# A change to a kernel

A Trainium2 kernel in raw Bass. Each change is traced through the code before it is run; then its result is given, and at the end why.

## The inputs

From the reference program:

~~~python
D_MODEL = 1024
BATCH = 1
SEQ = 512
DEPTH = 2
PLE_DIM = 256
MLA_HEADS = 8
MLA_NOPE = 64
MLA_ROPE = 32
MLA_V = 64
MLA_QK = MLA_NOPE + MLA_ROPE
MLA_Q_LORA = 384
MLA_KV_LORA = 128
ROPE_THETA = 10000.0
Q_BLOCK = 128
FNET_GROUPS = 4
GQA_Q_HEADS = 8
GQA_KV_HEADS = 2
GQA_GROUP = GQA_Q_HEADS // GQA_KV_HEADS
GQA_HEAD_DIM = 64
WINDOW = 128
WIN_BLOCK = 128
FFN_DIM = -(-8 * D_MODEL // (3 * 256)) * 256
RMS_EPS = 1e-6
IN_SPLITS = (MLA_Q_LORA, MLA_KV_LORA, MLA_ROPE,
             GQA_Q_HEADS * GQA_HEAD_DIM, GQA_KV_HEADS * GQA_HEAD_DIM, GQA_KV_HEADS * GQA_HEAD_DIM,
             D_MODEL, D_MODEL, D_MODEL)
IN_COLS = sum(IN_SPLITS)
HEAD_DIM = 64
A_HEADS = 8
B_HEADS = 4
DILATED_CONFIGS = ((128, 1), (512, 4), (2048, 16))
MAX_WINDOW = 2048
A_WIDTH = A_HEADS * HEAD_DIM
B_QK_WIDTH = B_HEADS * 2 * HEAD_DIM
B_V_WIDTH = B_HEADS * 2 * HEAD_DIM
ATTN_IN = 3 * A_WIDTH + 2 * B_QK_WIDTH + B_V_WIDTH
ATTN_OUT = A_WIDTH + B_V_WIDTH
LRU_WIDTH = D_MODEL
def setup_inputs(seed=0):
    out = dict(first_inputs(seed))
    for name, value in second_inputs(seed + 1).items():
        if name != "x":
            out[name + "_2"] = value
    return out
def setup_inputs(seed=0):
    import zlib
    import numpy as np
    out = dict(_drawn_inputs(seed))
    spreads = {}
    factors = {'mla_q_norm': 4.023,
     'gqa_sink': 5.316,
     'attn_norm_2': 6.695,
     'a_q_norm_2': 8.0,
     'a_k_norm_2': 8.0,
     'b_q_norm_2': 8.0,
     'b_k_norm_2': 8.0,
     'b_sub_norm_2': 8.0,
     'b_lam_q1_2': 7.848,
     'b_lam_k1_2': 8.0,
     'rec_norm_2': 8.0,
     'rec_conv_b_2': 5.307,
     'rec_gate_a_b_2': 58.297,
     'rec_gate_x_b_2': 56.971,
     'ffn_norm_2': 5.825,
     'ffn_conv_b_2': 8.0}
    for name, (base, spread) in spreads.items():
        noise = np.random.default_rng([zlib.crc32(name.encode()), seed]).standard_normal(out[name].shape)
        drawn = base * np.exp(spread * noise) if base else spread * noise
        out[name] = __import__('jax').numpy.asarray(drawn.astype(out[name].dtype))
    for name, factor in factors.items():
        out[name] = (out[name] * factor).astype(out[name].dtype)
    return out
~~~

## The kernel

This version passes the check below. Parts that the changes do not touch are left out, as marked.

~~~python
from contextlib import ExitStack
import numpy as np
import concourse.bass as bass
from concourse import mybir
P = 128
SEQ = 512
ST = SEQ // P
DM = 1024
DT = DM // P
LAYERS = 2
FFN1 = 2816
FT1 = FFN1 // P
FFN2 = 3 * DM
FT2 = FFN2 // P
MLA_H, MLA_QK, MLA_NOPE, MLA_ROPE, MLA_V = 8, 96, 64, 32, 64
# ... lines 16 to 27 left out
FGROUP = 256
# ... lines 29 to 43 left out
SLOTS = 4
BLOCKS = 8
AHEAD = 3
BANKS = 4
LAG = 3
# ... lines 49 to 56 left out
    at, n = {}, 0
# ... lines 58 to 67 left out
    for name, tiles in names:
        at[name] = n
# ... lines 70 to 72 left out
def unit_list():
# ... lines 74 to 77 left out
    def gates_and_branch(name, l, rows, gate, tiles=range(DT)):
# ... lines 79 to 104 left out
    def conv_ffn(l):
# ... lines 106 to 130 left out
class Stage:
    def __init__(self, kind, reps, units, tiles, per, *, u0, t0, base, rb=None, width=0, where=None, src=None, dst=None,
                 gain=None, n=0, stat=False, y=None, gy=None, t=0, made=None, kt=0, first=False, last=False, op=0, mode=None,
                 heads=0, comps=1, out=None, l=0, proj=None, rope=None, qk=None, att=None, norm=None, taps=0, ahead=None, put_off=False):
        self.kind, self.reps, self.units, self.tiles, self.per = kind, reps, units, tiles, per
        self.u0, self.t0, self.base = u0, t0, base
        self.rb, self.width, self.where = rb, width, where
        self.src, self.dst, self.gain, self.n, self.stat = src, dst, gain, n, stat
        self.y, self.gy, self.t, self.made, self.kt = y, gy, t, made, kt
# ... lines 140 to 146 stand in the diff
        return self.u0 + r * self.units + j
    def bank(self, k):
        if self.kind in HOSTS:
            k %= BANKS - 1
        return (self.t0 + k) % BANKS
    def use(self, k, r=0):
        if self.kind in HOSTS:
            n = BANKS - 1
            return (self.t0 + k % n) // BANKS + k // n
        return (self.t0 + k) // BANKS + r * (self.tiles // BANKS)
# ... lines 157 to 161 left out
def plan():
    steps, count = [], {}
    at = [0, 0]
    def add(kind, reps=1, units=0, tiles=0, per=(), **opt):
        st = Stage(kind, reps, units, tiles, dict(per), u0=at[0], t0=at[1], base=dict(count), **opt)
        at[0] += reps * units
        at[1] += reps * tiles
        for k, v in st.per.items():
            count[k] = count.get(k, 0) + reps * v
        steps.append(st)
        return st
    def norm(rb, width, where="now", ahead=None):
        per = {k: 1 for k in ("norm_summed", "mean_square_ready", "factors_ready")}
# ... lines 175 to 178 left out
        return add("norm", per=per, rb=rb, width=width, where=where, ahead=None if ahead is None else early(ahead))
    def early(k):
        EARLY.add(at[0] + k)
        return at[0] + k
    def operand(src, dst, gain, n, stat, y=None, gy=None, t=0, made=None, ahead=None):
        per = {"operand_hi_ready": n, "operand_ready": n}
# ... lines 185 to 195 stand in the diff
            per |= {"operand_hi_ready": 2, "operand_ready": 2}
        return add("branch", reps, 4, 4, per, kt=kt, src=src, first=first, last=last, op=op, norm=norms, t=t)
    def out_y(src, kt, y, op=None):
        n, op = -(-kt // BLOCKS), need(kt) if op is None else op
        add("zero", per={"sum_cleared": 1})
        return add("out_y", 2, 4 * n, 4, {"square_added": 4}, kt=kt, src=src, y=y, op=op, put_off=True)
    def residual(src, kt, gain):
        n, op = -(-kt // BLOCKS), need(kt)
        per = {}
# ... lines 205 to 211 left out
        per = {k: n for k in ("scores_ready", "exp_ready", "probs_ready", "probs_turned", "turned_copied")}
# ... lines 213 to 219 left out
    tables = add("tables1", per={"table_stepped": 16, "table_looked_up": 9})
    start = add("init", tiles=DT, per={"rows_turned": DT, "dft_hi_ready": 1, "dft_lo_ready": 1})
    for l in range(LAYERS):
        if l == 0:
# ... lines 224 to 233 stand in the diff
        attention("gqa", GQA_H // 2, "OC", l=l, proj=pr, made=fb)
        fb.tables = tables
        need_oc = need(GQA_H // 2)
        fb.cq = cq
        operand("CQ", "CQ", f"mla_q_norm{l}", QT, False, made=pr)
# ... lines 239 to 241 left out
        fb.proj.begun = True
        rp = add("rope", tiles=1, per={"rope_rotated": 1, "cos_applied": 1, "rope_added": 1, "rope_keys_doubled": 1, "rope_keys_spread": 1}, proj=pr)
        heads = add("mla_heads", units=5, tiles=20, per={"part_multiplied": 4 + 11, "rope_scaled": 1}, op=need_cq, made=cq)
        bm = add("branch_mla", units=2 * (DT - 2), tiles=16, per={"gate_ready": DT - 2, "product_ready": DT - 2}, kt=GQA_H // 2, src="OC", op=need_oc, t=2)
        attention("mla", MLA_H // 2, "OA", l=l, rope=rp, made=bm)
        bm.att.qk = heads
        branch(MLA_H // 2, "OA", False, True)
# ... lines 249 to 260 stand in the diff
        add("ple_in", tiles=2, per={"ple_turned": 2, "operand_hi_ready": 2, "operand_ready": 2}, made=load)
        out_y("F1", FT1, "YH", op)
        first = add("ple_first", units=1, tiles=4, per={"ple_projected": 3}, op=need(2), put_off=True)
# ... lines 264 to 275 stand in the diff
    diff = attention("banded", DIL_H // 2 + DIFF_H, "O2", l=0, qk=qk)
    sub = add("sub_norm", att=diff, per={"out_square_ready": 4, "out_squares_summed": 1, "out_mean_ready": 1, "out_factors_ready": 1, "out_factors_spread": 4, "out_scaled": 4, "operand_hi_ready": 4, "operand_ready": 4}, ahead=early(3))
    sub.res = residual("O2", DT, "ffn_norm_20")
    sub.res.halves = True
    def conv_ffn(l, gain):
# ... lines 281 to 290 left out
        per={"conv_begun": DT, "conv_tap_added": 3 * DT, "part_multiplied": 14, "gate_ready": DT, "decay_ready": DT, "tanh_ready": DT, "decay_squared": DT, "decay_rest_ready": DT, "root_ready": DT,
             "gated_input_ready": DT, "scan_input_ready": DT, "scan_done": DT, "product_ready": DT, "operand_hi_ready": 2 * DT, "operand_ready": 2 * DT},
# ... lines 293 to 298 left out
def build(nc, wall, wnyq, xin, pin, posi, posc, cols, consts, gmask, dft, dftc, dil, lamv, out_):
    with ExitStack() as ctx:
# ... lines 301 to 312 left out
        X = place("X", [P, DT, SEQ])
        h_at = base[0]
        HH, HL = place("HH", [P, DT, SEQ], F32R), place("HL", [P, DT, SEQ], F32R)
        YH = place("YH", [P, DT, SEQ], at=h_at + 16 * KB)
# ... lines 317 to 319 left out
        WLO = place("WLO", [P, SLOTS, BLOCKS * P], F32R, at=w_at)
        WHI = place("WHI", [P, SLOTS, BLOCKS * P], F32R)
# ... lines 322 to 329 left out
        RC = {k: place(f"RC{k}", [P, 16]) for k in "XYQK"}
# ... lines 331 to 348 left out
        def work(name, shape, at, dt=F32):
# ... lines 350 to 356 left out
        OBH, OBL = work("OBH", [P, DT, UH], 53, F32R), work("OBL", [P, DT, UH], 61.5, F32R)
        WF, WN, NY = work("WF", [P, FOLDED, 2 * FGROUPS * P], 70), work("WN", [P, DM], 78), work("NY", [P, UH], 82)
        MG = work("MG", [P, DT, SEQ], 84)
# ... lines 360 to 364 left out
        CQH, CQL = work("CQH", [P, 4, SEQ], 28, F32R), work("CQL", [P, 4, SEQ], 36, F32R)
        QA, KA, VA = work("QA", [P, MLA_H, SEQ], 10), work("KA", [P, MLA_H, SEQ], 44), work("VA", [P, ST, SEQ], 0)
        OCH, OCL = work("OCH", [P, 4, SEQ], 60, F32R), work("OCL", [P, 4, SEQ], 68, F32R)
        OAH, OAL = work("OAH", [P, 4, SEQ], 60, F32R), work("OAL", [P, 4, SEQ], 68, F32R)
        MGH, MGL = work("MGH", [P, DT, SEQ], 28, F32R), work("MGL", [P, DT, SEQ], 44, F32R)
        F1H, F1L = work("F1H", [P, FT1, SEQ], 0, F32R), work("F1L", [P, FT1, SEQ], 44, F32R)
        POH, POL, PROWS = work("POH", [P, 2, SEQ], 92, F32R), work("POL", [P, 2, SEQ], 96, F32R), work("PROWS", [P, ST, PLE], 88)
        YP = work("YP", [P, DT, SEQ], 16)
# ... lines 373 to 383 left out
        pair = {"H": (HH, HL), "OB": (OBH, OBL), "OC": (OCH, OCL), "OA": (OAH, OAL), "MG": (MGH, MGL), "CQ": (CQH, CQL),
                "F1": (F1H, F1L), "O2": (O2H, O2L), "F2": (F2H, F2L), "RO": (ROH, ROL)}
        source = {"X": X, "CQ": CQ, "YH": YH, "YP": YP}
        RB = {"X": RBX, "Q": RBQ, "K": RBK}
# ... lines 388 to 394 stand in the diff
        bank_free = [sem(f"bank_free{b}") for b in range(BANKS)]
        x_in = [sem(f"x_in{h}") for h in range(2)]
        const_in = sem("const_in")
        ld, pos_in, turn_in = sem("ld"), sem("pos_in"), sem("turn_in")
        cst = sem("cst")
        S = {}
# ... lines 401 to 404 left out
        for st in STEPS:
            for name in st.per:
                sig(name)
        def repeat(e, st, body, peel=0):
# ... lines 409 to 418 left out
        def col(name, t=0):
            c = COL[name] + t
            return COLS[:, c:c + 1] if isinstance(c, int) else COLS[:, bass.ds(c, 1)]
# ... lines 422 to 429 left out
        def probs_at(st, q, c=None):
# ... lines 431 to 451 left out
        def half(h, n=HD):
            return slice((h % 2) * n, (h % 2) * n + n)
        def placed(i):
            return i // 2 + 1, (i + 1) // 2
        def qk_bank(st, i):
# ... lines 457 to 464 stand in the diff
        def _(sp):
            rows = xin.rearrange("o (s p) d -> p (o s) d", p=P)
            for h in range(2):
                cut = slice(h * SEQ, (h + 1) * SEQ)
                sp.dma_start(XROWS[:, :, cut], rows[:, :, cut]).then_inc(x_in[h], 16)
# ... lines 470 to 473 left out
            for part in range(2):
                sp.dma_start(TDRAW[:, part, :], dftc[part]).then_inc(turn_in, 16)
            left = (NU - SLOTS) // SLOTS
            with sp.Fori(0, left) as i:
                for s in range(SLOTS):
                    sp.wait_ge(unit_used, i * SLOTS + s + 1)
                    sp.dma_start(WRAW[:, s, :], wall[bass.ds((i + 1) * SLOTS + s, 1)].rearrange("o p n -> (o p) n"))\
                      .then_inc(raw[s], 16)
            for u in range(SLOTS + left * SLOTS, NU):
                sp.wait_ge(unit_used, u - SLOTS + 1)
                sp.dma_start(WRAW[:, u % SLOTS, :], wall[u]).then_inc(raw[u % SLOTS], 16)
        @block.tensor
        def _(pe):
            def weights(u):
                pe.wait_ge(wt_lo, u + 1)
# ... lines 489 to 492 left out
            def tile(st, j, k, r, src, kt, k0=0, ready=None, start=True, stop=True):
# ... lines 494 to 497 left out
                hi, lo = src
                for i in range(kt):
                    if ready is not None:
                        pe.wait_ge(S["operand_ready"], ready + k0 + i + 1)
# ... lines 502 to 507 left out
            def norm_sum(st):
                if st.at("factor_rows_ready", 0) > 0:
                    pe.wait_ge(S["factor_rows_ready"], st.at("factor_rows_ready", 0))
                pe.wait_ge(S["square_added"], st.at("square_added", 0))
# ... lines 512 to 596 left out
                        tile_part(st, 2 * n, 3 * n, pair["H"], DT, 0, 2)
# ... lines 598 to 600 left out
                        tile_part(st, 2 * n, 3 * n, pair["H"], DT, 2, DT)
# ... lines 602 to 604 left out
                        tile_part(after, 0, 0, pair["H"], DT, 0, 3)
                        cq_sums(st.cq, att)
                    elif q == 2 * DT + 1:
                        tile_part(after, 0, 0, pair["H"], DT, 3, DT)
# ... lines 609 to 628 left out
                                tile(st, j, j, r, pair["H"], DT)
# ... lines 630 to 640 left out
                    tile(st, j, j, 0, pair["H"], DT)
# ... lines 642 to 646 left out
            def mla_heads(st):
                hi, lo = pair["CQ"]
# ... lines 649 to 670 left out
                for t in range(ST):
                    pe.wait_ge(bank_free[st.bank(k)], st.use(k))
                    at = slice(t * P, (t + 1) * P)
                    whi = WHI[:, s, :].rearrange("p (h c) -> p h c", c=P)[:, :, MLA_NOPE:P]
                    wlo = WLO[:, s, :].rearrange("p (h c) -> p h c", c=P)[:, :, MLA_NOPE:P]
# ... lines 676 to 680 left out
            def rope(st):
                pr = st.proj
# ... lines 683 to 686 left out
            def score_operands(st, g, c, t):
                a, b = spans(st.mode, t)
                at, ks, rows = slice(t * P, (t + 1) * P), slice(a * P, b * P), half(c)
# ... lines 690 to 778 left out
            def branch_mla(st):
                att = st.att
                attention_ready(att)
                pe.wait_ge(S["operand_ready"], st.op + st.kt)
# ... lines 783 to 791 left out
                        tile_part(st, 2 * r, 2 * r, pair["H"], DT, 4 * part_, 4 * part_ + 4)
# ... lines 793 to 805 left out
            def part(st, j, k, src, i, start, stop):
                s = st.unit(j) % SLOTS
                return three(ps[st.bank(k)][:, :], (slice(None), s, slice(i * P, i * P + P)), src[0][:, i, :], src[1][:, i, :],
                             start, stop)
# ... lines 810 to 824 stand in the diff
                mm.then_inc(unit_used, 1)
                if st.norm is not None:
                    norm_sum(st.norm)
                opened(st, 3)
# ... lines 829 to 835 left out
                    tile(st, j, j, 0, pair["H"], DT, ready=st.op if j == 0 else None)
# ... lines 837 to 840 left out
            def opening_fast(st):
                for j in range(2):
                    opened(st, j)
                for i in range(DT):
                    pe.wait_ge(S["operand_ready"], st.op + i + 1)
# ... lines 846 to 849 left out
                    for j in range(2):
                        mm = part(st, j, j, pair["H"], i, i == 0, i == DT - 1)
                        if i == DT - 1:
                            mm.then_inc(unit_used, 1)
                for j in range(2, 4):
                    tile(st, j, j, 0, pair["H"], DT)
# ... lines 856 to 862 stand in the diff
                repeat(pe, st, body, 1)
            def qkv(st):
                def body(r):
                    first = isinstance(r, int) and r == 0 and st.norm is not None
                    for m in range(st.units // 2):
# ... lines 868 to 878 stand in the diff
                                pe.wait_ge(bank_free[st.bank(k)], st.use(k, r))
                            o = ps[st.bank(k)][:, (s % 2) * 2 * P:(s % 2 + 1) * 2 * P].rearrange("p (a c) -> p a c", a=2)
                            for t in range(DT):
                                at = slice(s * P, (s + 1) * P)
                                whi, wlo = (w[:, s0:s0 + 2, t * P:(t + 1) * P] for w in (WHI, WLO))
                                pe.matmul(o, HH[:, t, at], whi, start=t == 0, stop=False)
                                pe.matmul(o, HH[:, t, at], wlo, start=False, stop=False)
                                mm = pe.matmul(o, HL[:, t, at], whi, start=False, stop=t == DT - 1)
                            if s == 1:
# ... lines 888 to 907 stand in the diff
                f = QK_ORDER[i]
                if i >= 8:
                    pe.wait_ge(S["placed_by_act"], placed(i - 8)[0])
                    pe.wait_ge(S["placed_by_dve"], placed(i - 8)[1])
# ... lines 912 to 922 left out
            def half_tile(st, j, part_):
                if part_ == 0:
                    opened(st, j)
                for i in range(4 * part_, 4 * part_ + 4):
                    pe.wait_ge(S["operand_ready"], st.op + i + 1)
# ... lines 928 to 956 left out
            def ple_rows(st, j, k0, m):
# ... lines 958 to 962 left out
                mm.then_inc(unit_used if m == 3 else S["ple_projected"], 1)
            def ple_first(st):
                pe.wait_ge(S["operand_ready"], st.op + 2)
# ... lines 966 to 972 left out
            def ple(st):
# ... lines 974 to 978 left out
                    tile(st, j, j + 3, 0, pair["H"], DT)
            def recurrent(st):
                def gates(j, k0, n0):
                    weights(st.unit(j))
                    sl = st.unit(j) % SLOTS
                    for m in range(4):
                        pe.wait_ge(S["operand_ready"], st.at("operand_ready", n0 + m + 1))
                        for g in range(2):
# ... lines 987 to 989 left out
                            three(ps[st.bank(k)][:, :], (slice(None), sl, slice(c, c + P)), XRH[:, n0 + m, :], XRL[:, n0 + m, :],
                                  True, True).then_inc(S["part_multiplied"] if 2 * m + g < 7 else unit_used, 1)
                opening_fast(st)
                tile(st, 4, 4, 0, pair["H"], DT)
                gates(5, 5, 0)
                for j in range(6, 11):
                    tile(st, j, j + 7, 0, pair["H"], DT)
                gates(11, 18, 4)
                for j in range(12, 18):
                    tile(st, j, j + 14, 0, pair["H"], DT)
# ... lines 1000 to 1018 left out
        def _(act):
            def split_early(n):
                s = n % SLOTS
                act.wait_ge(raw[s], 16 * (n // SLOTS + 1))
                act.activation(WHI[:, s, :], WRAW[:, s, :], ACT.Copy).then_inc(wt_hi, 1)
            def split_of(st, j, r=0):
# ... lines 1025 to 1028 left out
                if isinstance(r, int) and n + r * st.units in FOLDS:
                    f = FOLDS[n + r * st.units]
                    act.wait_ge(S["weights_folded"], 2 * f + 2)
                    act.activation(WHI[:, s, :], WF[:, f % FOLDED, :], ACT.Copy).then_inc(wt_hi, 1)
                    return
                act.wait_ge(raw[s], 16 * (n // SLOTS + 1) + r * (16 * (st.units // SLOTS)) if st.units % SLOTS == 0
                            else 16 * (n // SLOTS + 1))
                act.activation(WHI[:, s, :], WRAW[:, s, :], ACT.Copy).then_inc(wt_hi, 1)
            def square(st, src, i, r=0, done="square_ready", slot=None):
                if st.at("square_added", i - 1) > 0:
                    act.wait_ge(S["square_added"], st.at("square_added", i - 1, r))
                act.activation(SQ[:, i % 2 if slot is None else slot, :], src, ACT.Square)\
                   .then_inc(S[done] if isinstance(done, str) else done, 1)
# ... lines 1042 to 1045 left out
            def turns(st):
                act.wait_ge(turn_in, 16 * TURN_LOADS)
                act.activation(TDH[:, :, :], TDRAW[:, :, :], ACT.Copy).then_inc(S["dft_hi_ready"], 1)
# ... lines 1049 to 1054 left out
                act.wait_ge(S["table_stepped"], st.at("table_stepped", 11))
                act.activation(SIN[:, :], ANG[:, :], ACT.Sin).then_inc(S["table_looked_up"], 1)
                act.activation(TURN[:, :], ANG[:, :], ACT.Abs).then_inc(S["table_looked_up"], 1)
            def cosines(st):
                act.wait_ge(S["table_stepped"], st.at("table_stepped", 12))
                act.activation(COS[0:MLA_QK, :], TURN[0:MLA_QK, :], ACT.Sin).then_inc(S["table_looked_up"], 1)
                act.activation(COS[MLA_QK:P, :], ANG[MLA_QK:P, :], ACT.Sin).then_inc(S["table_looked_up"], 1)
            def operand(st):
                src, (hi, lo) = source[st.src], pair[st.dst]
                if st.made is not None and st.made.kind == "proj":
                    for k in range(4):
# ... lines 1066 to 1079 stand in the diff
                    for i in range(st.n):
                        square(st, src[:, i, :], i)
            def norm(st):
                if st.ahead is not None:
                    split_early(st.ahead)
                if st.where == "columns":
# ... lines 1086 to 1089 left out
                act.activation(RB[st.rb][:, :], stat_ps[:, :], ACT.Copy).then_inc(S["factor_rows_ready"], 1)
            def fourier(st):
                for part in range(2):
                    act.dma_start(DFT[:, part, :, :], dft[part].rearrange("(s p) n -> p s n", p=P)).then_inc(S["dft_loaded"], 16)
                act.wait_ge(S["nyquist_cleared"], st.at("nyquist_cleared", 2))
                act.dma_start(WN[0:FGROUPS, :], wnyq[st.l]).then_inc(S["nyquist_loaded"], 16)
                for k in range(2 * ST):
                    pair_, s = k // ST, k % ST
                    act.wait_ge(S["channels_transformed"], st.at("channels_transformed", k + 1))
                    act.activation(PG[:, s, 2 * pair_:2 * pair_ + 2, :], ps[st.bank(k)][:, :].rearrange("p (g n) -> p g n", g=2),
                                   ACT.Copy, scale=RC["X"][:, s:s + 1]).then_inc(bank_free[st.bank(k)], 1)
                for i in range(2 * FGROUPS):
                    k = COLS_EVEN + i
                    act.wait_ge(S["tokens_transformed"], st.at("tokens_transformed", i + 1))
                    act.activation(OBH[:, i, :], ps[st.bank(k)][:, 0:UH], ACT.Copy).then_inc(S["operand_hi_ready"], 1)
                k = NYQUIST
                act.wait_ge(S["tokens_transformed"], st.at("tokens_transformed", 9))
                act.activation(NY[0:FGROUPS, :], ps[st.bank(k)][0:FGROUPS, 0:UH], ACT.Copy).then_inc(bank_free[st.bank(k)], 1)
            def fourier_branch(st):
                att = st.att
                for q in range(att.heads * ST + DEPTH + 1):
# ... lines 1111 to 1119 left out
                    if n < DT and not odd:
                        act.wait_ge(bank_free[st.bank(3 * n)], st.use(3 * n) + 1)
                        act.activation(GT[:, :], GT[:, :], ACT.Tanh, scale=0.5).then_inc(S["gate_ready"], 1)
                    elif n < DT:
# ... lines 1124 to 1127 left out
                        act.activation(TM[:, n % 2, 0:UH], ps[st.bank(k)][:, 0:UH], ACT.Copy, scale=0.5).then_inc(bank_free[st.bank(k)], 1)
                heads_hi(att, unit_used, st.unit(2 * DT - 1) + 1)
                act.wait_ge(wt_lo, FOLD_UNITS[DT * st.l + DT - 1] + 1)
                for k, bank in ((0, 5), (1, 4)):
                    act.wait_ge(S["cq_spread"], st.cq.at("cq_spread", k + 1))
                    act.activation((RBQ, RBK)[k][:, :], ps[bank][:, :], ACT.Copy).then_inc(S["cq_rows_ready"], 1)
# ... lines 1134 to 1140 left out
            def heads_hi(att, done, at):
                act.wait_ge(done, at)
                for g in range(att.heads):
# ... lines 1144 to 1148 left out
                    act.activation(pair[att.out][0][:, g, :], x, ACT.Copy).then_inc(S["operand_hi_ready"], 1)
# ... lines 1150 to 1211 left out
            def exponentials(st, q):
# ... lines 1213 to 1219 left out
                for c in range(2):
                    p = probs_at(st, q, c)
                    x, w_, scale = {"mla": (score_bank(st, q, c), w, MLA_QK ** -0.5), "gqa": (p, w + 1, 1.0)}.get(mode, (p, w, 1.0))
# ... lines 1223 to 1266 left out
                            act.activation(tile_of(t, HH), tile_of(t, X), ACT.Copy, scale=col(st.gain, t)).then_inc(S["operand_hi_ready"], 1)
                            act.activation(SQ[:, k % 2, :], tile_of(t, X), ACT.Square).then_inc(S["square_ready"], 1)
# ... lines 1269 to 1272 left out
            def swiglu(st):
                def body(r):
                    first = isinstance(r, int) and r == 0
# ... lines 1276 to 1283 left out
                            act.activation(tile_of(r * 2 + j // 2, F1H), TM[:, j // 2, :], ACT.Copy).then_inc(S["operand_hi_ready"], 1)
# ... lines 1285 to 1303 left out
            def ple(st):
# ... lines 1305 to 1330 left out
            def qkv(st):
                def body(r):
                    for m in range(st.units // 2):
                        split_of(st, 2 * m, r)
                        for s in range(ST):
# ... lines 1336 to 1342 left out
                            a = act.activation(dst, ps[st.bank(k)][:, (s % 2) * 2 * P:(s % 2 + 1) * 2 * P], ACT.Copy,
                                               scale=RC["X"][:, s:s + 1])
# ... lines 1345 to 1378 left out
            def conv_ffn(st):
# ... lines 1380 to 1389 left out
                            act.activation(tile_of(r * 2 + j // 2, F2H), SG[:, j, :], ACT.Copy).then_inc(S["operand_hi_ready"], 1)
# ... lines 1391 to 1489 left out
            does = dict(init=init, operand=operand, norm=norm, fourier=fourier, fourier_branch=fourier_branch, branch=branch, branch_mla=branch_mla, proj=proj, mla_heads=mla_heads,
                        rope=rope, attention=attention, out_y=out_y, residual=residual, swiglu=swiglu, ple_load=ple_load, ple_in=ple_in, ple_first=ple_first,
                        ple=ple, tables2_load=tables2_load, tables2=tables2, qkv=qkv, qk_norm=qk_norm, sub_norm=sub_norm, conv_ffn=conv_ffn,
# ... lines 1493 to 1497 left out
        def _(dve):
            def init(st):
# ... lines 1500 to 1502 left out
                for t in range(DT):
                    dve.wait_ge(S["rows_turned"], st.at("rows_turned", t + 1))
                    dve.tensor_copy(X[:, t, :], ps[st.bank(t)][:, :]).then_inc(bank_free[st.bank(t)], 1)
                dve.wait_ge(ld, 16)
            def turns(st):
                dve.wait_ge(S["dft_hi_ready"], st.at("dft_hi_ready", 1))
                dve.tensor_tensor(TDL[:, :, :], TDRAW[:, :, :], TDH[:, :, :].bitcast(F32), ALU.subtract).then_inc(S["dft_lo_ready"], 1)
# ... lines 1510 to 1540 left out
            def operand(st):
                src, (hi, lo) = source[st.src], pair[st.dst]
                if st.y:
                    dve.wait_ge(S["factors_spread"], st.at("factors_spread", 0))
# ... lines 1545 to 1565 stand in the diff
                        dve.wait_ge(S["square_ready"], st.at("square_ready", i + 1))
                        add_square(st, i, 0, i % 2)
            def norm(st):
                dve.wait_ge(S["norm_summed"], st.at("norm_summed", 1))
                if st.at("factor_rows_ready", 0) > 0:
                    dve.wait_ge(S["factor_rows_ready"], st.at("factor_rows_ready", 0))
                dve.tensor_scalar(VAR[:, 0:ST], stat_ps[:, 0:ST], 1.0 / st.width, EPS, ALU.mult, ALU.add).then_inc(S["mean_square_ready"], 1)
            def zero(st):
                dve.memset(ACC[:, :], 0.0).then_inc(S["sum_cleared"], 1)
            def add_square(st, k, r, slot):
                dve.wait_ge(S["square_added"], st.at("square_added", k, r))
                dve.wait_ge(S["sum_cleared"], st.at("sum_cleared", 1 if first_of(st) else 0))
                dve.tensor_tensor(ACC[:, :], ACC[:, :], SQ[:, slot, :], ALU.add).then_inc(S["square_added"], 1)
            def remainder(st, dst, src, k, r, gain=None):
                hi, lo = dst
                dve.wait_ge(S["operand_hi_ready"], st.at("operand_hi_ready", k, r))
                if gain is None:
                    dve.tensor_tensor(lo, src, hi.bitcast(F32), ALU.subtract).then_inc(S["operand_ready"], 1)
                else:
                    dve.scalar_tensor_tensor(lo, src, gain, hi.bitcast(F32), ALU.mult, ALU.subtract).then_inc(S["operand_ready"], 1)
# ... lines 1586 to 1589 left out
            def fold(n):
                f, s, half_ = FOLDS[n], n % SLOTS, FGROUPS * P
                dve.wait_ge(raw[s], 16 * (n // SLOTS + 1))
# ... lines 1593 to 1597 left out
            def fourier(st):
                for i in range(2 * FGROUPS):
                    k = COLS_EVEN + i
                    dve.wait_ge(S["operand_hi_ready"], st.at("operand_hi_ready", i + 1))
                    dve.tensor_tensor(OBL[:, i, :], ps[st.bank(k)][:, 0:UH], OBH[:, i, :].bitcast(F32), ALU.subtract)\
                       .then_inc(bank_free[st.bank(k)], 1)
            def fourier_branch(st):
# ... lines 1605 to 1607 left out
                for q in range(att.heads * ST + DEPTH + 1):
# ... lines 1609 to 1614 left out
                    if 1 <= n <= DT and not odd:
                        dve.wait_ge(S["gate_ready"], st.at("gate_ready", n))
                        dve.wait_ge(S["unfolded"], st.at("unfolded", n))
                        dve.wait_ge(bank_free[st.bank(3 * n - 2)], st.use(3 * n - 2) + 1)
                        dve.scalar_tensor_tensor(MG[:, n - 1, :], GT[:, :], 1.0, MG[:, n - 1, :], ALU.add, ALU.mult).then_inc(S["product_ready"], 1)
                    if q == 2 * DT:
                        dve.wait_ge(S["cq_summed"], st.cq.at("cq_summed", 1))
# ... lines 1622 to 1624 left out
                    if n < DT and not odd:
                        fold_of(st, 2 * n)
                        dve.wait_ge(unit_used, st.unit(2 * n) + 1)
                        if n:
                            dve.wait_ge(S["product_ready"], st.at("product_ready", n))
# ... lines 1630 to 1643 left out
            def heads_lo(att, split, uses):
                hi, lo = pair[att.out]
# ... lines 1646 to 1664 left out
                        dve.scalar_tensor_tensor(MG[:, t, :], TM[:, 0, :], 0.5, MG[:, t, :], ALU.mult, ALU.add).then_inc(S["product_ready"], 1)
# ... lines 1666 to 1696 left out
                        dve.tensor_tensor(tile_of(t, MG), tile_of(t, MG), TM[:, j // 2, :], ALU.add).then_inc(S["product_ready"], 1)
# ... lines 1698 to 1836 left out
            def swiglu(st):
# ... lines 1838 to 1848 left out
                        dve.tensor_tensor(TM[:, k, :], TM[:, k, :], SG[:, k, :], ALU.mult).then_inc(S["product_ready"], 1)
# ... lines 1850 to 1854 left out
                    dve.tensor_tensor(POL[:, t, :], ps[st.bank(t)][:, :], POH[:, t, :].bitcast(F32), ALU.subtract).then_inc(S["operand_ready"], 1)
                    dve.wait_ge(S["operand_ready"], st.at("operand_ready", t + 1))
                    dve.engine_nop().then_inc(bank_free[st.bank(t)], 1)
            def ple(st):
# ... lines 1859 to 1861 left out
                for n in range(DT):
                    gate, k = (n, n) if n < 4 else (n + 1, n + 4)
                    dve.wait_ge(bank_free[st.bank(k)], st.use(k) + 1)
                    rows = (st.made, n) if n < 4 else (st, n)
                    dve.wait_ge(bank_free[rows[0].bank(rows[1])], rows[0].use(rows[1]) + 1)
                    dve.tensor_tensor(YP[:, n, :], YP[:, n, :], SG[:, n % 4, :], ALU.mult).then_inc(S["product_ready"], 1)
# ... lines 1868 to 1908 left out
            def qkv(st):
# ... lines 1910 to 1953 left out
            def conv_ffn(st):
# ... lines 1955 to 1966 left out
                            dve.tensor_tensor(SG[:, j, :], conv_ps[j][:, :], SG[:, j - 1, :], ALU.mult).then_inc(S["product_ready"], 1)
# ... lines 1968 to 2004 left out
                    dve.tensor_tensor(GG[:, n, :], GG[:, n, :], RT[:, n, :], ALU.mult).then_inc(S["product_ready"], 1)
# ... lines 2006 to 2055 left out
            does = dict(init=init, operand=operand, norm=norm, zero=zero, fourier=fourier, fourier_branch=fourier_branch, branch=branch, branch_mla=branch_mla, proj=proj,
                        mla_heads=mla_heads, rope=rope, attention=attention, out_y=out_y, residual=residual, swiglu=swiglu,
                        ple_in=ple_in, ple=ple, tables2=tables2, qkv=qkv, qk_norm=qk_norm, sub_norm=sub_norm, zero_u=zero_u,
                        conv_ffn=conv_ffn, recurrent=recurrent)
# ... lines 2060 to 2063 left out
        def _(pool):
            def remainder_of(st, j, r=0):
# ... lines 2066 to 2074 left out
                pool.tensor_tensor(WLO[:, s, :], whole, WHI[:, s, :].bitcast(F32), ALU.subtract).then_inc(wt_lo, 1)
# ... lines 2076 to 2084 left out
            def units(st):
# ... lines 2086 to 2090 left out
                repeat(pool, st, body, st.reps if last or st.put_off else 1)
            def operand(st):
                src, (hi, lo) = source[st.src], pair[st.dst]
                if st.stat and not first_of(st):
# ... lines 2095 to 2107 stand in the diff
                            pool.wait_ge(S["square_added"], st.at("square_added", i))
                        pool.tensor_tensor(ACC[:, :], ACC[:, :], SQ[:, i % 2, :], ALU.add).then_inc(S["square_added"], 1)
                    if i in st.ahead:
                        remainder_early(st.ahead[i])
# ... lines 2112 to 2152 left out
            def fourier_branch(st):
                att = st.att
                pool.wait_ge(S["table_stepped"], st.tables.at("table_stepped", 16))
# ... lines 2156 to 2158 left out
                for q in range(att.heads * ST + 1):
# ... lines 2160 to 2163 left out
                    if q in (3, 4):
                        pool.wait_ge(S["cq_square_ready"], st.cq.at("cq_square_ready", q - 1))
                        if q == 4:
                            pool.wait_ge(S["cq_square_added"], st.cq.at("cq_square_added", 1))
# ... lines 2168 to 2170 left out
                pool.wait_ge(S["cq_mean_ready"], st.cq.at("cq_mean_ready", 2))
# ... lines 2172 to 2204 left out
    for n, (name, layer, r0, rows, c0, cols) in enumerate(UNITS):
# ... lines 2206 to 2237 left out
def tables():
# ... lines 2239 to 2253 left out
    scale = 1.0 / np.sqrt(SEQ * FGROUP)
# ... lines 2255 to 2280 left out
~~~

## The check

Each version is built for the chip and then run in the instruction-level simulator with its race detector on. The run must end, and the outputs must be finite and agree with the reference within bounds. A version can fail by a data race, a semaphore race, a deadlock, NaN or inf, wrong values, a read of memory that it has not written, or a refusal by the build. The simulator fills memory that was never written with NaN and refuses most reads of bytes that still belong to an earlier tile.

## Change 1, to the kernel above

~~~diff
--- before.py
+++ after.py
@@ -140,7 +140,7 @@
         self.first, self.last, self.op, self.mode, self.heads, self.comps = first, last, op, mode, heads, comps
         self.out, self.l, self.proj, self.rope, self.qk, self.att = out, l, proj, rope, qk, att
         self.norm, self.taps, self.ahead, self.put_off = norm, taps, ahead, put_off
-        self.tables, self.halves, self.begun, self.cq = None, False, False, None
+        self.tables, self.halves, self.begun, self.cq, self.op_hi = None, False, False, None, 0
     def at(self, signal, k, r=0):
         return self.base.get(signal, 0) + r * self.per.get(signal, 0) + k
     def unit(self, j, r=0):
@@ -185,11 +185,13 @@
         if stat:
             per |= {"square_ready": n, "sum_cleared": 1, "square_added": n}
         if y:
-            per |= {"update_ready": n, "residual_updated": n}
+            per |= {"update_ready": n, "residual_updated": n, "residual_kept": n}
         return add("operand", per=per, src=src, dst=dst, gain=gain, n=n, stat=stat, y=y, gy=gy, t=t, made=made,
                    ahead={k: early(v) if v >= AHEAD else v for k, v in (ahead or {}).items()})
     def need(kt):
         return count["operand_ready"] - kt
+    def need_hi(kt):
+        return count["operand_hi_ready"] - kt
     def branch(kt, src, first, last, op=None, norms=(), reps=4, t=0):
         op, per = need(kt) if op is None else op, {"gate_ready": 2} | ({} if first else {"product_ready": 2})
         if last:
@@ -224,10 +226,11 @@
             operand("X", "H", "norm_mix_pre0", DT, True, made=start, ahead={3: 0, 5: 1, 6: 2, 7: 3})
         else:
             operand("X", "H", f"norm_mix_pre{l}", DT, True, y="YP", gy=f"norm_ple{l - 1}", ahead={1: 3})
-        op = need(DT)
+        op, op_hi = need(DT), need_hi(DT)
         n = norm("X", DM, "inner", ahead=4)
         pr = add("proj", units=11, tiles=12, per={"keys_copied": 4, "values_turned": 1}, op=op, norm=n, made=start if l == 0 else None)
         pr.tables = tables if l == 0 else None
+        pr.op_hi = op_hi
         f = add("fourier", tiles=2 * ST + 2 * FGROUPS + 1, per={"channels_transformed": 8, "tokens_transformed": 9, "operand_hi_ready": 8, "dft_loaded": 32, "nyquist_cleared": 2, "nyquist_loaded": 16}, op=op, made=start, l=l)
         cq = add("cq_norms", per={"cq_square_ready": QT + 1, "cq_square_added": QT - 1, "cq_summed": 1, "cq_mean_ready": 2, "cq_factors_ready": 1, "cq_spread": 2, "cq_rows_ready": 2}, proj=pr)
         fb = add("fourier_branch", units=2 * DT, tiles=4 * DT, per={"weights_folded": 2 * DT, "gate_ready": DT, "unfolded": DT, "product_ready": DT}, made=f)
@@ -249,12 +252,12 @@
         out_y("MG", DT, "YH")
         norm("Y", DM)
         operand("X", "H", f"norm_ffn_pre{l}", DT, True, y="YH", gy=f"norm_mix_post{l}", ahead={1: 3})
-        op = need(DT)
+        op, op_hi = need(DT), need_hi(DT)
         n = norm("X", DM, "inner", ahead=4)
         load = add("ple_load", per={"ple_loaded": 16}, l=l)
         if l == LAYERS - 1:
             tables2 = add("tables2_load", per={"tables_loaded": 32})
-        add("swiglu", FT1 // 2, 4, 4, {"gate_ready": 2, "product_ready": 2, "operand_hi_ready": 2, "operand_ready": 2}, op=op, norm=n)
+        add("swiglu", FT1 // 2, 4, 4, {"gate_ready": 2, "product_ready": 2, "operand_hi_ready": 2, "operand_ready": 2}, op=op, norm=n).op_hi = op_hi
         op = need(FT1)
         if l == LAYERS - 1:
             add("tables2", per={"tables_stepped": 7, "table_exps_ready": 2, "decay_abs_ready": 1, "decay_stepped": LP_STEPS + 1}, made=tables2)
@@ -264,12 +267,14 @@
         first.norm = norm("Y", DM, "woven")
         operand("X", "H", None, DT, False, y="YH", gy=f"norm_ffn_post{l}", ahead={1: 3})
         add("zero", per={"sum_cleared": 1})
-        add("ple", units=9, tiles=12, per={"ple_projected": 3, "product_ready": DT, "square_ready": DT, "square_added": DT}, op=need(DT), made=first, put_off=True)
+        op_hi = need_hi(DT)
+        add("ple", units=9, tiles=12, per={"ple_projected": 3, "product_ready": DT, "square_ready": DT, "square_added": DT}, op=need(DT), made=first,
+            put_off=True).op_hi = op_hi
         norm("Y", DM)
     operand("X", "H", "attn_norm_20", DT, True, y="YP", gy=f"norm_ple{LAYERS - 1}", ahead={1: 3})
-    op = need(DT)
+    op, op_hi = need(DT), need_hi(DT)
     n = norm("X", DM, "columns")
-    add("qkv", 4, 4, 4, {"part_multiplied": 2}, op=op, norm=n)
+    add("qkv", 4, 4, 4, {"part_multiplied": 2}, op=op, norm=n).op_hi = op_hi
     v = add("qkv", 1, 8, 8, {"part_multiplied": 4, "qk_square_ready": 16, "qk_square_summed": 16, "qk_factors_stepped": 3, "qk_normed": 16}, n=8, op=op)
     qk = add("qk_norm", per={"qk_turned": 16, "placed_by_act": 8, "placed_by_dve": 8}, made=v)
     v.qk = qk
@@ -388,7 +393,7 @@
         ps = [ctx.enter_context(nc.psum_tensor(f"ps{b}", [P, SEQ], F32)) for b in range(8)]
         turn_ps, stat_ps = ps[6:8], ps[7]
         conv_ps = ps[4:8]
-        update_ps = ps[4:6]
+        update_ps = ps[4:7]
         raw = [sem(f"raw{s}") for s in range(SLOTS)]
         wt_hi, wt_lo = sem("wt_hi"), sem("wt_lo")
         unit_used = sem("unit_used")
@@ -457,8 +462,6 @@
             return ps[4 + i % 8] if i % 8 < 4 else ps[st.bank(i % 8 - 4)]
         def first_of(st):
             return st.made is not None and st.made.kind == "init"
-        def on_pool(st, i):
-            return st.y is not None and not st.gain and i % 2 == 1
         ROWS, COLS_EVEN, COLS_ODD, NYQUIST = 0, 2 * ST, 2 * ST + FGROUPS, 2 * ST + 2 * FGROUPS
         block = ctx.enter_context(nc.Block())
         @block.sync
@@ -810,15 +813,27 @@
             def opened(st, j):
                 weights(st.unit(j))
                 pe.wait_ge(bank_free[st.bank(j)], st.use(j))
+            def high(st, j, i):
+                k = st.unit(j) % SLOTS
+                at = (slice(None), k, slice(i * P, i * P + P))
+                pe.matmul(ps[st.bank(j)][:, :], WHI[at], HH[:, i, :], start=i == 0, stop=False)
+                pe.matmul(ps[st.bank(j)][:, :], WLO[at], HH[:, i, :], start=False, stop=False)
+            def low(st, j, i):
+                k = st.unit(j) % SLOTS
+                return pe.matmul(ps[st.bank(j)][:, :], WHI[:, k, i * P:i * P + P], HL[:, i, :], start=False, stop=i == DT - 1)
             def opening_slow(st):
                 for j in range(3):
                     opened(st, j)
                 for i in range(DT + LAG):
                     if i < DT:
-                        pe.wait_ge(S["operand_ready"], st.op + i + 1)
+                        pe.wait_ge(S["operand_hi_ready"], st.op_hi + i + 1)
                         for j in range(2):
-                            mm = part(st, j, j, pair["H"], i, i == 0, i == DT - 1)
-                            if i == DT - 1:
+                            high(st, j, i)
+                    if 1 <= i <= DT:
+                        pe.wait_ge(S["operand_ready"], st.op + i)
+                        for j in range(2):
+                            mm = low(st, j, i - 1)
+                            if i == DT:
                                 mm.then_inc(unit_used, 1)
                     if i >= LAG:
                         mm = part(st, 2, 2, pair["H"], i - LAG, i == LAG, i == DT + LAG - 1)
@@ -856,7 +871,7 @@
             def loop_h(st):
                 def body(r):
                     if isinstance(r, int) and r == 0:
-                        (opening_fast if st.kind == "conv_ffn" else opening_slow)(st)
+                        (opening_fast if st.op_hi == 0 else opening_slow)(st)
                         return
                     for j in range(4):
                         tile(st, j, j, r, pair["H"], DT)
@@ -868,11 +883,13 @@
                         if st.qk is not None and m == 3:
                             for i in range(4):
                                 turn_qk(st.qk, i)
+                        if first:
+                            if m == 0:
+                                weights(st.unit(1))
+                                opening_rows(st)
+                            continue
                         weights(st.unit(2 * m + 1, r))
                         s0 = st.unit(2 * m) % SLOTS
-                        if first and m == 0:
-                            opening_rows(st, s0)
-                            continue
                         for s in range(ST):
                             k = 2 * m + s // 2
                             if s % 2 == 0:
@@ -888,20 +905,39 @@
                                 mm.then_inc(S["part_multiplied"], 1)
                         mm.then_inc(unit_used, 2)
                 repeat(pe, st, body, 1)
-            def opening_rows(st, s0):
+            def opening_rows(st):
+                def rows(m, t, passes):
+                    s1 = st.unit(2 * m) % SLOTS
+                    whi, wlo = (w[:, s1:s1 + 2, t * P:(t + 1) * P] for w in (WHI, WLO))
+                    for s in range(ST):
+                        k = 2 * m + s // 2
+                        o = ps[st.bank(k)][:, (s % 2) * 2 * P:(s % 2 + 1) * 2 * P].rearrange("p (a c) -> p a c", a=2)
+                        at = slice(s * P, (s + 1) * P)
+                        if "high" in passes:
+                            pe.matmul(o, HH[:, t, at], whi, start=t == 0 and s % 2 == 0, stop=False, skip_group_check=True)
+                            mm = pe.matmul(o, HH[:, t, at], wlo, start=False, stop=False, skip_group_check=True)
+                        if "low" in passes:
+                            mm = pe.matmul(o, HL[:, t, at], whi, start=False, stop=t == DT - 1, skip_group_check=True)
+                            if s == 1 and t == DT - 1:
+                                mm.then_inc(S["part_multiplied"], 1)
+                    return mm
                 for k in range(2):
                     pe.wait_ge(bank_free[st.bank(k)], st.use(k))
-                for t in range(DT):
-                    pe.wait_ge(S["operand_ready"], st.op + t + 1)
-                    whi, wlo = (w[:, s0:s0 + 2, t * P:(t + 1) * P] for w in (WHI, WLO))
-                    for s in range(ST):
-                        o = ps[st.bank(s // 2)][:, (s % 2) * 2 * P:(s % 2 + 1) * 2 * P].rearrange("p (a c) -> p a c", a=2)
-                        at = slice(s * P, (s + 1) * P)
-                        pe.matmul(o, HH[:, t, at], whi, start=t == 0 and s % 2 == 0, stop=False, skip_group_check=True)
-                        pe.matmul(o, HH[:, t, at], wlo, start=False, stop=False, skip_group_check=True)
-                        mm = pe.matmul(o, HL[:, t, at], whi, start=False, stop=t == DT - 1, skip_group_check=True)
-                        if s == 1 and t == DT - 1:
-                            mm.then_inc(S["part_multiplied"], 1)
+                for t in range(DT + LAG):
+                    if t < DT:
+                        pe.wait_ge(S["operand_hi_ready"], st.op_hi + t + 1)
+                        rows(0, t, ("high",))
+                    if 1 <= t <= DT:
+                        pe.wait_ge(S["operand_ready"], st.op + t)
+                        mm = rows(0, t - 1, ("low",))
+                        if t == DT:
+                            mm.then_inc(unit_used, 2)
+                    if t == LAG:
+                        weights(st.unit(3))
+                        for k in range(2, 4):
+                            pe.wait_ge(bank_free[st.bank(k)], st.use(k))
+                    if t >= LAG:
+                        mm = rows(1, t - LAG, ("high", "low"))
                 mm.then_inc(unit_used, 2)
                 norm_sum(st.norm)
             def turn_qk(st, i):
@@ -1066,14 +1102,18 @@
                         act.wait_ge(bank_free[st.made.bank(k)], st.made.use(k) + 1)
                 for i in range(st.n):
                     t = st.t + i
+                    x = src[:, t, :]
                     if st.y:
                         act.wait_ge(S["residual_updated"], st.at("residual_updated", i + 1))
+                        x = update_ps[i % 3][:, :]
                     if first_of(st):
                         act.wait_ge(bank_free[st.made.bank(i)], st.made.use(i) + 1)
                     scale = dict(scale=col(st.gain, i)) if st.gain else {}
-                    act.activation(hi[:, t, :], src[:, t, :], ACT.Copy, **scale).then_inc(S["operand_hi_ready"], 1)
+                    act.activation(hi[:, t, :], x, ACT.Copy, **scale).then_inc(S["operand_hi_ready"], 1)
                     if st.stat and not first_of(st):
-                        square(st, src[:, t, :], i)
+                        square(st, x, i)
+                    if st.y:
+                        act.activation(X[:, i, :], x, ACT.Copy).then_inc(S["residual_kept"], 1)
                     if i in st.ahead:
                         split_early(st.ahead[i])
                 if first_of(st):
@@ -1545,21 +1585,21 @@
                     dve.wait_ge(S["operand_ready"], st.at("operand_ready", 0))
                 for i in range(st.n + 1):
                     if st.y and i < st.n:
-                        dve.scalar_tensor_tensor(update_ps[i % 2][:, :], source[st.y][:, i, :], col(st.gy, i), stat_ps[:, :], ALU.mult,
-                                                 ALU.mult).then_inc(S["update_ready"], 1)
+                        now = update_ps[i % 3][:, :]
+                        if i > 2:
+                            dve.wait_ge(S["residual_kept"], st.at("residual_kept", i - 2))
+                        dve.scalar_tensor_tensor(now, source[st.y][:, i, :], col(st.gy, i), stat_ps[:, :], ALU.mult, ALU.mult).then_inc(S["update_ready"], 1)
                         dve.wait_ge(S["update_ready"], st.at("update_ready", i + 1))
-                        dve.tensor_tensor(X[:, i, :], X[:, i, :], update_ps[i % 2][:, :], ALU.add).then_inc(S["residual_updated"], 1)
-                    if i and not on_pool(st, i - 1):
+                        dve.tensor_tensor(now, X[:, i, :], now, ALU.add).then_inc(S["residual_updated"], 1)
+                    if i:
                         t = st.t + i - 1
-                        if i > 1 and on_pool(st, i - 2):
-                            dve.wait_ge(S["operand_ready"], st.at("operand_ready", i - 1))
                         dve.wait_ge(S["operand_hi_ready"], st.at("operand_hi_ready", i))
                         h = hi[:, t, :].bitcast(F32)
+                        x = update_ps[(i - 1) % 3][:, :] if st.y else src[:, t, :]
                         if st.gain:
-                            dve.scalar_tensor_tensor(lo[:, t, :], src[:, t, :], col(st.gain, i - 1), h, ALU.mult, ALU.subtract)\
-                               .then_inc(S["operand_ready"], 1)
+                            dve.scalar_tensor_tensor(lo[:, t, :], x, col(st.gain, i - 1), h, ALU.mult, ALU.subtract).then_inc(S["operand_ready"], 1)
                         else:
-                            dve.tensor_tensor(lo[:, t, :], src[:, t, :], h, ALU.subtract).then_inc(S["operand_ready"], 1)
+                            dve.tensor_tensor(lo[:, t, :], x, h, ALU.subtract).then_inc(S["operand_ready"], 1)
                 if first_of(st):
                     dve.memset(ACC[:, :], 0.0).then_inc(S["sum_cleared"], 1)
                     for i in range(st.n):
@@ -2095,13 +2135,6 @@
                     pool.memset(ACC[:, :], 0.0).then_inc(S["sum_cleared"], 1)
                     pool.wait_ge(S["sum_cleared"], st.at("sum_cleared", 1))
                 for i in range(st.n):
-                    if on_pool(st, i):
-                        t = st.t + i
-                        pool.wait_ge(S["operand_hi_ready"], st.at("operand_hi_ready", i + 1))
-                        if i and not on_pool(st, i - 1):
-                            pool.wait_ge(S["operand_ready"], st.at("operand_ready", i))
-                        h = hi[:, t, :].bitcast(F32)
-                        pool.tensor_tensor(lo[:, t, :], src[:, t, :], h, ALU.subtract).then_inc(S["operand_ready"], 1)
                     if st.stat and not first_of(st):
                         pool.wait_ge(S["square_ready"], st.at("square_ready", i + 1))
                         if i:
~~~

### Trace

1. Hunks in order.
- `Stage`: new field `op_hi`, 0 by default.
- `operand`: new signal `residual_kept`, n per stage with `y`. `need_hi` is added, and `op_hi` is set for proj, swiglu, ple and the first qkv.
- `update_ps`: `ps[4:6]` becomes `ps[4:7]`. `on_pool` is removed.
- PE `opening_slow`: high passes wait on `operand_hi_ready`, low passes trail by one tile. `loop_h` chooses its opening by `op_hi`.
- PE qkv: `opening_rows` covers both unit pairs and banks 0 to 3.
- ACT operand: reads the update bank and writes X.
- DVE operand: leaves the sum in PSUM and computes every remainder.
- Pool operand: its remainder block is gone.

2. Counts. The l=0 operand is the first stage shown adding `operand_hi_ready`, 8 of them, so `need_hi(DT)` gives 0 there. Can that zero send proj to the wrong opening? The choice `st.op_hi == 0` stands in `loop_h`; proj's own function is partly left out, and `opening_slow` itself works with base 0: its waits are 1 to 8. swiglu gets a later, positive base. conv_ffn is given none, so it keeps the fast opening. For ple, a `zero` stage lies between operand and `need_hi`, but it adds only `sum_cleared`.

3. `opening_slow`, DT=8, LAG=3.
- i=0: wait hi 1, four high matmuls, start on tile 0 for banks j=0 and 1.
- i=1: high tile 1, wait `operand_ready` op+1, low tile 0.
- i=3: high 3, low 2, then unit 2 tile 0; its lo was awaited at i=1.
- i=8: no high; wait op+8, low tile 7 with stop, and each of two matmuls increments `unit_used`.
- i=10: unit 2 tile 7 ends and increments once.

Three increments, in unit order. Unit 2 at i reads lo tile i-3, and at least i-2 lo tiles have been awaited. Accumulation in each bank opens once, with `start=i == 0` for units 0 and 1 and with `i == LAG` for unit 2.

4. `opening_rows`. In the first body, m=0 calls it and both m values `continue`, so two pairs must be done inside.
- t=0: `rows(0,0,high)`. s=0 starts bank 0; s=1 has start False on cleared bits, and so overwrites its half, as the Trainium skill's PSUM page describes for a group after another's `first_mm`. Bank 1 is the same at s=2 and 3.
- t=3: `weights(st.unit(3))`, waits for banks 2 and 3, then `rows(1,0,...)`.
- t=8: low 7 of pair 0, `part_multiplied` at s=1, `unit_used` +2.
- t=10: pair 1 tile 7, second `part_multiplied`, then +2 at the end.

The totals are 2 and 4, equal to `per` and to four units.

5. Does `weights(unit 3)` hang, since `norm_sum` now comes after it and ACT runs norm before qkv? The operand before qkv has `ahead={1: 3}`, so ACT `split_early` and Pool `remainder_early` treat unit 3 inside operand. Unit 2 sits below AHEAD; the same early availability is needed by `opened(st, 2)` in swiglu. Four units fit the four slots, so unit 3 needs no use of units 0 to 2. Banks 2 and 3 were last used by ple, whose output YP feeds this operand. The wait can therefore be met.

6. DVE ring of three banks.
- i=0: slot 0 gets the update, then `tensor_tensor(now, X[:, 0], now)` after `update_ready` 1.
- i=1: slot 1, then lo tile 0 from slot 0 after hi 1.
- i=3: waits `residual_kept` 1, then overwrites slot 0. ACT has issued hi, square and the X copy of tile 0 in that order, and its queue is strict FIFO; the DVE read of slot 0 came at i=1, and the wait on `update_ready` at i=2 covers it.
- i=7: waits kept 5 and reuses slot 1, last held by tile 4.
- i=8: lo tile 7 only, from slot 1.

No slot is overwritten too early. There is no cycle: kept(i-2) needs only updates up to i-3 and Pool's square additions.

7. X. DVE reads `X[:, i]`, increments `residual_updated`, and ACT then waits for it before writing `X[:, i]` at the tile's end. WAR is closed. Later DVE readers in the next operand wait `factors_spread`, which follows norm factors produced after this ACT stage. The last copy, tile 7 from `ps[5]`, may run beside PE's next work, which uses banks 0 to 3 and `ps[7]` first. Later uses of `ps[4]` to `ps[6]` follow norm and ACT work; some of those lines are left out.

8. Aliasing. YH lies at `h_at + 16 * KB`. HH holds 8*512*4 = 16384 bytes, so YH covers HL. At trip i DVE reads YH tile i and then writes HL tile i-1. With Pool's half removed, both belong to one in-order engine. At i=1 it reads tile 1 and overwrites tile 0, which has already been read. The early high passes touch HH only.

9. Operands. `tensor_tensor(now, X, now)` has one PSUM input. The fused update reads SBUF and `stat_ps`. lo reads x from PSUM and h from SBUF. All meet the one PSUM tensor input limit, and PSUM outputs are fp32.

10. Pool. Its removed waits guarded its own remainder writes. What is left waits `square_ready` and `square_added`. `operand_ready` now has a single incrementer here, so its order is simpler. `sum_cleared` is untouched.

11. One bank, two readers. After hi i+1, DVE reads slot i%3 for lo while ACT reads the same bank for the square and the X copy. Nothing orders these. The Trainium skill's PSUM page says ScalarE and VectorE reads of one bank and quadrant at once do collide on silicon. Does the check see it? Neither access writes, so the bytes cannot differ by order; whether the simulator counts a read beside a read as a conflict is not printed. This stays the open risk. Every write to these banks is ordered against both readers by steps 6 and 7.

12. Weighing. Counts, accumulation flags, slot reuse, X ordering and the YH overlay all close. The riskiest new access is the ring overwrite at i=3, closed by `dve.wait_ge(S["residual_kept"], st.at("residual_kept", i - 2))`. The overlapping reads of step 11 are the main way this could still fail, as a bank conflict. The forecast is a pass with that reservation.

Verdict before the run: it passes the check (chance of passing: 66 in 100).

### Result

The version failed with a data race.

~~~text
PsumBankConflict: PSUM bank conflict (core 0): DVE READ(ps4) and the earlier Activation READ(ps4) both use PSUM bank 4, partitions 0-31, and nothing orders them: the earlier instruction is Activation instruction #334 and engine DVE is only synchronized with Activation instructions through #332.
Prior Instruction I-12655 : ACT Activation out=[dt.float32@X_51_set:[[4096, 128], [1, 512]]] in=[dt.float32@ps4_set:[[512, 128], [1, 512]], 0, 1, 0] func=ActivationFunctionType.Copy  update:S[residual_kept]++1
Current Instruction I-16333 : DVE TensorScalarPtr wait:S[operand_hi_ready]>=37 out=[dt.float32r@HL_53_set:[[4096, 128], [1, 512]]] in=[dt.float32@ps4_set:[[512, 128], [1, 512]], dt.float32@COLS_68_set+20:[[589, 128], [1, 1]], dt.float32@HH_52_set:[[4096, 128], [1, 512]]] op0=AluOpType.mult reverse0=False op1=AluOpType.subtract reverse1=False apply_transpose=False is_tensor_scalar_addr=False is_scalar_tensor_tensor=True is_tensor_tensor_scan=False negate_second_output=False  update:S[operand_ready]++1
~~~

## Trying a fix

Step 11 found it. The ACT instruction #334 is the `X` copy counted by `residual_kept`; DVE's wait for `operand_hi_ready` 37, ffn operand tile 0, reaches only #332. The remainder must also await `residual_kept` i, which follows the square too. One line serves every `st.y` operand.

~~~diff
--- before.py
+++ after.py
@@ -1597,4 +1597,6 @@
                         h = hi[:, t, :].bitcast(F32)
                         x = update_ps[(i - 1) % 3][:, :] if st.y else src[:, t, :]
+                        if st.y:
+                            dve.wait_ge(S["residual_kept"], st.at("residual_kept", i))
                         if st.gain:
                             dve.scalar_tensor_tensor(lo[:, t, :], x, col(st.gain, i - 1), h, ALU.mult, ALU.subtract).then_inc(S["operand_ready"], 1)
~~~

At trip i the remainder of tile i-1 now follows ACT's hi, square and copy of that tile, so no reads of its bank overlap. ACT needs only the update already issued and Pool's square additions, so no cycle forms. Counts stay the same, and `operand_ready` now also covers the last copy. The remaining risk is a fault behind this first one: the swiglu or qkv opening, or `ps[6]` against left-out users. Chance of passing: 84 in 100.

The patched version passed the check.

The run confirms that waiting for `residual_kept` clears the conflict and that no second fault showed; the patched version was not run on a chip. The line cures the fault. It gives up the overlap of the remainder with ACT's late reads and makes the `i > 2` wait redundant. "ACT needs only" is false: `split_early` also waits for `raw[s]`. Nor "must" the remainder wait: ACT could await `operand_ready` before its square and copy.

## Why change 1 failed

The Trainium skill's PSUM page decides it: two engines may not use one bank and quadrant at once, reads against reads included. A chip is harmed too: the page measured `PSUM_COLLISION`, status 1004 and mostly wrong data for a ScalarE read beside a VectorE read. This kernel on a chip: not run. Before the change ACT read `src` in SBUF, so these lines shared no bank.

The trace in hindsight. Step 11 had the right pair and said "Nothing orders these". It went wrong by adding "Neither access writes, so the bytes cannot differ by order" and by leaving open whether a read beside a read counts. The check does count it, and the PSUM page cited in that step says that colliding reads mostly return wrong data, so the byte argument is false as well. Step 12 then ranked the ring overwrite as the riskiest access and kept a certain lack of order as a reservation.

Step 6 holds for overwrites after ACT's reads, since `residual_kept` follows the last ACT read, but it tested only reuse of a slot and not overlap inside one tile's life. Its sentence that `kept(i-2)` "needs only updates up to i-3 and Pool's square additions" is false too: with `ahead={1: 3}`, the copies after tile 1 also stand behind the wait for `raw[s]` in `split_early`. The patched version awaits the same signal earlier, before the remainder.

Step 8 credits an in-order engine for the YH overlay. HL tile i-1 overlays YH tile i-1, so the wait on `update_ready` for tile i-1, one trip before the write of HL tile i-1, is what orders it.

To carry over. When a change moves an intermediate into PSUM and lets ACT and DVE both read it, list every access to each bank and quadrant by engine, and require an ordering between each cross-engine pair on the same bank and quadrant, reads against reads included. A signal raised by the first of several reads on one engine does not cover the later ones.
